# A change to a kernel

A Trainium2 kernel in Tile. Each change is traced through the code before it is run; then its result is given, and at the end why.

## The inputs

From the reference program:

~~~python
D_MODEL = 1024
BATCH = 1
SEQ = 256
DEPTH = 2
MEM_LEN = 256
HG_HEADS = 8
HG_KDIM = 128
HG_VDIM = 128
HG_QK_W = HG_HEADS * HG_KDIM
HG_WIDTH = HG_HEADS * HG_VDIM
HG_CHUNK = 64
MLA_HEADS = 8
MLA_NOPE = 64
MLA_ROPE = 32
MLA_VDIM = 64
MLA_WIDTH = MLA_HEADS * MLA_VDIM
MLA_Q_RANK = 256
MLA_KV_RANK = 128
ROPE_THETA = 10000.0
Q_BLOCK = 128
MEM_HEADS = 4
MEM_HDIM = 128
MEM_WIDTH = MEM_HEADS * MEM_HDIM
MIX_WIDTH = HG_WIDTH + MLA_WIDTH + MEM_WIDTH
IN_SIZES = (HG_QK_W, HG_QK_W, HG_WIDTH, HG_WIDTH,
            MLA_Q_RANK, MLA_KV_RANK, MLA_ROPE, MLA_WIDTH,
            MEM_WIDTH, MEM_WIDTH)
IN_WIDTH = sum(IN_SIZES)
IN_OFFSETS = tuple(int(v) for v in np.cumsum(IN_SIZES)[:-1])
DEEPNORM_ALPHA = (2 * DEPTH) ** 0.25
DEEPNORM_BETA = (8 * DEPTH) ** -0.25
RMS_EPS = 1e-6
LN_EPS = 1e-5
NEG_BIG = -1e30
DEPTH_2 = 1
MIX_WIDTH_2 = D_MODEL
ATTN_WIDTH = MIX_WIDTH_2 // 2
POOL_WIDTH = MIX_WIDTH_2 - ATTN_WIDTH
N_HEADS = 8
HEAD_DIM = ATTN_WIDTH // N_HEADS
def setup_inputs(seed=0):
    out = dict(first_inputs(seed))
    for name, value in second_inputs(seed + 1).items():
        if name != "x":
            out[name + "_2"] = value
    return out
def setup_inputs(seed=0):
    import zlib
    import numpy as np
    out = dict(_drawn_inputs(seed))
    spreads = {}
    factors = {'mem': 5.214,
     'hgrn_lb_logits': 3.47,
     'hgrn_out_norm': 7.725,
     'mla_q_norm': 8.0,
     'mla_kv_norm': 8.0,
     'w_mla_uq': 3.646,
     'w_mla_uk': 4.003,
     'w_mla_uv': 2.78,
     'w_mem_k': 5.885,
     'w_mem_v': 5.088,
     'b_ada_2': 4.083,
     'norm1_g_2': 3.833,
     'norm2_g_2': 2.785}
    for name, (base, spread) in spreads.items():
        noise = np.random.default_rng([zlib.crc32(name.encode()), seed]).standard_normal(out[name].shape)
        drawn = base * np.exp(spread * noise) if base else spread * noise
        out[name] = __import__('jax').numpy.asarray(drawn.astype(out[name].dtype))
    for name, factor in factors.items():
        out[name] = (out[name] * factor).astype(out[name].dtype)
    return out
~~~

## The kernel

This version passes the check below. Parts that the changes do not touch are left out, as marked.

~~~python
import math
import numpy as np
import concourse.bass as bass
import concourse.tile as tile
from concourse import mybir
F = mybir.dt.float32
R = mybir.dt.float32r
I32 = mybir.dt.int32
U32 = mybir.dt.uint32
AF = mybir.ActivationFunctionType
OP = mybir.AluOpType
AX = mybir.AxisListType
NOSYNC = mybir.DependencyInfo(mybir.DependencyClass.NoSync, mybir.DependencyReason.DATA)
PSUM = bass.MemoryType.PSUM
S = 256
D = 1024
NL = 2
ALPHA = (2 * NL) ** 0.25
RMS_EPS = 1e-6
LN_EPS = 1e-5
NEG = -1e30
LEVELS = (128, 64, 32, 16, 8, 4, 2, 1)
POOL_W = (2, 4, 8, 16)
KORD = (0, 1, 3, 2)
OQ, OF, OI, OG, OCQ, OMG, OMQ, OMEMG = 0, 1024, 2048, 3072, 4096, 4512, 5024, 5536
# ... lines 26 to 38 left out
        same = (p[:, None] // (2 * h)) == (p[None, :] // (2 * h))
# ... lines 40 to 63 left out
def _fm(w, c0, n):
    k = w.shape[0] // 128
    return [w[:, c:c + 256].reshape(k, 128, 256).transpose(1, 0, 2).reshape(128, -1) for c in range(c0, c0 + n, 256)]
def _tm(w, c0, n):
    k = w.shape[0] // 128
    out = []
    for c in range(c0, c0 + n, 512):
        a = w[:, c:c + 512].reshape(k, 128, 512).transpose(1, 0, 2)
        out += [a[:, j:j + 4].reshape(128, -1) for j in range(0, k, 4)]
    return out
def pack(inp):
# ... lines 75 to 79 left out
    o["pos"] = g["positions"].reshape(1, S)
    wu, wm, ws = [], [], []
    for l in range(NL):
        w = g["w_in"][l]
# ... lines 84 to 95 left out
        uq = np.concatenate([uq[..., :64].reshape(2, 128, 512), uq[..., 64:].reshape(2, 128, 256)], axis=-1)
        ws.append(np.concatenate([uq.transpose(1, 0, 2).reshape(128, 1536), g["w_mla_uk"][l], g["w_mla_uv"][l]], axis=1))
    o["wu"], o["wm"], o["ws"] = np.stack(wu), np.stack(wm), np.stack(ws)
    o["rows1"] = np.concatenate([g["hgrn_out_norm"], g["mla_q_norm"], g["mla_kv_norm"], g["ln_g"], g["ln_b"]], axis=1)
    o["lbl"] = g["hgrn_lb_logits"].reshape(2, 8, 128).transpose(2, 0, 1)
    cols = [g["c_2"].reshape(8, 128).T, g["norm1_g_2"].reshape(8, 128).T, g["norm2_g_2"].reshape(8, 128).T,
# ... lines 102 to 106 left out
    u = _fm(w2, 0, 1024) + _tm(w2, 1024, 1024)
    wo = g["w_out_2"][0].reshape(2, 4, 128, 2, 512)
    for kg in (1, 0):
        for cg in range(2):
            u.append(wo[kg, :, :, cg].transpose(1, 0, 2).reshape(128, 2048))
    u += _fm(g["peer_wq_2"][0], 0, 2048)
    o["wu2"] = np.stack(u)
    o["ws2"] = np.concatenate([g["pool_w_2"][0].transpose(1, 0, 2).reshape(128, 512),
                               g["peer_subkeys_2"][0].transpose(2, 0, 1).reshape(128, 256)], axis=1)
    pu = g["peer_u_2"][0].reshape(128, 64, 2, 8, 128)
    o["pu"] = pu.transpose(1, 4, 2, 3, 0).reshape(64, 128, 2048)
    o["pv"] = g["peer_v_2"][0].reshape(128, 64, 2048)
    return {k: np.ascontiguousarray(v) for k, v in o.items()}
class Prog:
    def __init__(self, tc, I):
        self.tc, self.nc, self.I = tc, tc.nc, I
        self.along, self.mod = [], {}
    def split(self, raw, n):
        nc = self.nc
        wh = self.wp.tile([128, 1024], R, name="wh")
        wl = self.wp.tile([128, 1024], R, name="wl")
        nc.scalar.activation(wh[:, :n], raw[:, :n], AF.Copy)
        nc.vector.tensor_tensor(wl[:, :n], raw[:, :n], wh[:, :n].bitcast(F), op=OP.subtract)
        return wh, wl
    def load(self, src, n):
        raw = self.wp.tile([128, 1024], F, name="raw")
        self.nc.sync.dma_start(raw[:, :n], src)
        return raw
    def unit(self, src, n=1024):
        return self.split(self.load(src, n), n)
    def half_units(self, src):
        for j in range(2):
            yield self.unit(src[:, j * 1024:(j + 1) * 1024])
            self.tick()
    def tick(self):
        while self.along:
            if next(self.along[0], self) is not self:
                return
            self.along.pop(0)
    def mm3(self, ps, a, b, start, stop):
        mm = self.nc.tensor.matmul
        mm(ps, a[0], b[0], start=start, stop=False)
        mm(ps, a[0], b[1], start=False, stop=False)
        return mm(ps, a[1], b[0], start=False, stop=stop)
    def feature(self, src, xt, pool=None):
        ps = self.bank([128, 2, S], pool)
        us = []
        for kg, u in enumerate(self.half_units(src)):
            us.append([t.rearrange("p (k c) -> p k c", k=4) for t in u])
        for m in range(2):
            for kg in range(2):
                for k in range(4):
                    self.mm3(ps[:, m, :], [t[:, k, m * 128:(m + 1) * 128] for t in us[kg]],
                             [t[:, k, :] for t in xt[kg]], kg == 0 and k == 0, kg == 1 and k == 3)
        return ps
    def bank(self, shape, pool=None):
        return (pool or self.pacc).tile(shape, F, name="bank")
    def token(self, srcs, xt, pool=None):
        ps = [self.bank([128, 512], pool) for _ in range(2)]
        n, last = 0, 4 * len(srcs) - 1
        for kg, src in enumerate(srcs):
            for u in self.half_units(src):
                u = [t.rearrange("p (k c) -> p k c", k=2) for t in u]
                for k in range(2):
                    for tt in range(2):
                        self.mm3(ps[tt], [t[:, n % 4, tt * 128:(tt + 1) * 128] for t in xt[kg]],
                                 [t[:, k, :] for t in u], n == 0, n == last)
                    n += 1
        return ps
    def xt_split(self, dst, ps, j):
        nc = self.nc
        nc.scalar.activation(dst[0][:, 2 * j:2 * j + 2, :], ps, AF.Copy)
        nc.vector.tensor_tensor(dst[1][:, 2 * j:2 * j + 2, :], ps, dst[0][:, 2 * j:2 * j + 2, :].bitcast(F), op=OP.subtract)
    def new_xt(self):
        return [self.xtp.tile([128, 4, S], R, name="xh"), self.xtp.tile([128, 4, S], R, name="xl")]
    def transposed(self, src):
        nc = self.nc
        dst = self.new_xt()
        for j in range(2):
            ps = self.pps.tile([128, 2, S], F, name="bank")
            for k in range(2):
                for tt in range(2):
                    nc.tensor.transpose(ps[:, k, tt * 128:(tt + 1) * 128],
                                        src[:, tt, (2 * j + k) * 128:(2 * j + k + 1) * 128], self.ident)
            self.xt_split(dst, ps, j)
        return dst
    def rstd(self, out, ss, scale, eps):
        self.nc.scalar.activation(out, ss, AF.Ln, scale=scale, bias=eps)
        self.nc.scalar.activation(out, out, AF.Exp, scale=-0.5)
    def silu_gate(self, ps, og=None):
        nc = self.nc
        gg = self.h4.tile([128, 2, 512], F, name="gg", bufs=2)
        for tt in range(2):
            g = gg[:, tt, :]
            nc.scalar.activation(g, ps[tt], AF.Exp, scale=-1.0)
            nc.vector.tensor_scalar(g, g, float(2.0 ** 62), None, op0=OP.min)
            nc.scalar.activation(g, g, AF.Ln, bias=1.0)
            nc.scalar.activation(g, g, AF.Exp, scale=-1.0)
            nc.vector.tensor_tensor(g, ps[tt], g, op=OP.mult)
            if og is not None:
                g3 = g.rearrange("p (h d) -> p h d", h=4)
                nc.vector.tensor_tensor(g3, g3, og[:, None, :].to_broadcast([128, 4, 128]), op=OP.mult)
        return gg
    def hgrn_pair(self, l, pair, psf, psq):
        nc = self.nc
        hs = slice(2 * pair, 2 * pair + 2)
        W = 2 * S
        e = self.h2.tile([128, 2, S], F, name="e")
        t2 = self.h2.tile([128, 2, S], F, name="t2")
        t3 = self.h2.tile([128, 2, S], F, name="d")
        q = self.h2.tile([128, 2, S], F, name="q")
        nc.scalar.activation(e, psf, AF.Exp, scale=-1.0)
        nc.vector.tensor_tensor(q, psq, self.oml[:, l, hs][:, :, None].to_broadcast([128, 2, S]), op=OP.mult)
        nc.vector.tensor_scalar(e, e, float(2.0 ** 62), None, op0=OP.min)
        nc.scalar.activation(t2, e, AF.Ln, bias=1.0)
# ... lines 222 to 230 left out
        at = self.h2.tile([128, 2, 3, 128], F, name="at")
        diag = at[:, :, 0:3:2, :]
        for li, half in enumerate(LEVELS + (0,)):
            if half:
                v = lambda t: t.rearrange("p (n w) -> p n w", w=2 * half)
                dt = self.h2.tile([128, W], F, name="d")
                qk = self.h2.tile([128, W], F, name="qk")
                nb = W // (2 * half)
                nc.vector.tensor_tensor(v(dt), v(b), v(b)[:, :, half - 1:half].to_broadcast([128, nb, 2 * half]), op=OP.subtract)
                nc.scalar.activation(v(dt)[:, :, half:], v(dt)[:, :, half:], AF.Exp)
                nc.scalar.activation(v(dt)[:, :, :half], v(dt)[:, :, :half], AF.Exp, scale=-1.0)
                nc.vector.tensor_tensor(v(qk)[:, :, :half], v(dt)[:, :, :half], v(kpf)[:, :, :half], op=OP.mult)
                nc.vector.tensor_tensor(v(qk)[:, :, half:], v(dt)[:, :, half:], v(qf)[:, :, half:], op=OP.mult)
                st, mv = qk, qk
            else:
                st, mv = kpf, qf
            ps = self.pph.tile([128, 2, 2, 128], F, name="bank")
# ... lines 248 to 254 left out
            if half == 128:
                nc.scalar.activation(at[:, :, 1, :], ps[:, :, 0, :], AF.Copy)
                continue
            mk = self.masks[:, li - 1, :][:, None, None, :].to_broadcast([128, 2, 2, 128])
            if half == 64:
                nc.vector.tensor_tensor(diag, ps, mk, op=OP.mult)
            else:
                nc.vector.copy_predicated(diag, mk.bitcast(I32), ps)
        return at
    def hgrn_out(self, ats, v):
        nc = self.nc
        y = self.h4.tile([128, 2, 512], F, name="y")
        for tt in range(2):
            ps = self.pph.tile([128, 4, 128], F, name="bank")
            for h in range(4):
                at = ats[h // 2]
                vs = [v[:, s, h * 128:(h + 1) * 128] for s in range(2)]
                if tt == 0:
                    nc.tensor.matmul(ps[:, h, :], at[:, h % 2, 0, :], vs[0], start=True, stop=True)
                else:
                    nc.tensor.matmul(ps[:, h, :], at[:, h % 2, 1, :], vs[0], start=True, stop=False)
                    nc.tensor.matmul(ps[:, h, :], at[:, h % 2, 2, :], vs[1], start=False, stop=True)
            sq = self.h2.tile([128, 4, 128], F, name="sq", bufs=1)
            ss = self.sm.tile([128, 4], F, name="ss")
# ... lines 279 to 281 left out
            self.rstd(ss, ss, 1.0 / 128, self.eps6)
            nc.vector.tensor_tensor(yt, ps, ss[:, :, None].to_broadcast([128, 4, 128]), op=OP.mult)
        return y
    def softmax(self, s, nh, nk, src):
        nc = self.nc
        mx = self.sm.tile([128, 4], F, name="mx")
        sm = self.sm.tile([128, 4], F, name="smx")
        nc.vector.tensor_reduce(mx[:, :nh], src, axis=AX.X, op=OP.max, negate=True)
        for h in range(nh):
            nc.scalar.activation(s[:, h, :], src[:, h, :], AF.Exp, bias=mx[:, h:h + 1], accum_out=sm[:, h:h + 1])
        nc.vector.reciprocal(sm[:, :nh], sm[:, :nh])
        return sm
    def p_transposed(self, s, nh, nk, pool):
        nc = self.nc
        kb = nk // 128
        pt = self.h2.tile([128, nh * kb, 128], F, name="pt")
        ps = self.bank([128, nh * kb, 128], pool)
        for h in range(nh):
            for k in range(kb):
                nc.tensor.transpose(ps[:, h * kb + k, :], s[:, h, k * 128:(k + 1) * 128], self.ident)
        nc.scalar.activation(pt, ps, AF.Copy)
        return pt
    def attend(self, tt, heads, nk, score, bias, v, dv, y, pools):
# ... lines 305 to 309 left out
        s = self.h2.tile([128, nh, nk], F, name="s")
        if bias is not None:
            bias(s, ps, heads, tt)
            sm = self.softmax(s, nh, nk, s)
        else:
            sm = self.softmax(s, nh, nk, ps)
        pt = self.p_transposed(s, nh, nk, pools[1])
# ... lines 317 to 322 left out
        y3 = y[:, tt, :].rearrange("p (h d) -> p h d", d=dv)[:, hs, :]
        nc.vector.tensor_tensor(y3, po, sm[:, :nh, None].to_broadcast([128, nh, dv]), op=OP.mult)
    def gated(self, y, gg):
        for tt in range(2):
            self.nc.vector.tensor_tensor(y[:, tt, :], y[:, tt, :], gg[:, tt, :], op=OP.mult)
        return self.transposed(y)
    def mla_qkv(self, l, pm, psk, rows, ws):
        nc = self.nc
        cn = self.ml.tile([128, 2, 384], F, name="cn")
        ss = self.sm.tile([128, 4], F, name="ss")
        sq = self.h2.tile([128, 384], F, name="sq", bufs=1)
# ... lines 334 to 341 left out
        cT = self.ml.tile([128, 3, S], F, name="cT")
        for k in range(3):
            ps = self.pps.tile([128, S], F, name="bank")
# ... lines 345 to 348 left out
        qn = self.ml.tile([128, 4, S], F, name="qn")
        qr = self.ml.tile([128, 2, S], F, name="qr")
        kn = self.ml.tile([128, 4, S], F, name="kn")
        v = self.ml.tile([128, 2, 512], F, name="v")
        for j in range(3):
            ps = self.pps.tile([128, 2, S], F, name="bank")
            for m in range(2):
                for k in range(2):
                    c = k * 768 + (2 * j + m) * 128
                    nc.tensor.matmul(ps[:, m, :], ws[:, c:c + 128], cT[:, k, :], start=k == 0, stop=k == 1)
            if j < 2:
                nc.scalar.activation(qn[:, 2 * j:2 * j + 2, :], ps, AF.Copy, scale=sc)
            else:
                nc.scalar.activation(qr, ps, AF.Copy, scale=sc)
        for j in range(2):
            ps = self.pps.tile([128, 2, S], F, name="bank")
            for m in range(2):
                c = 1536 + (2 * j + m) * 128
                nc.tensor.matmul(ps[:, m, :], ws[:, c:c + 128], cT[:, 2, :], start=True, stop=True)
            nc.scalar.activation(kn[:, 2 * j:2 * j + 2, :], ps, AF.Copy)
        for tt in range(2):
            ps = self.pps.tile([128, 512], F, name="bank")
            nc.tensor.matmul(ps, cT[:, 2, tt * 128:(tt + 1) * 128], ws[:, 2048:2560], start=True, stop=True)
            nc.scalar.activation(v[:, tt, :], ps, AF.Copy)
        ps = self.pps.tile([128, 2, S], F, name="bank")
        nc.tensor.matmul(ps, self.perm, qr, start=True, stop=True)
        tmp = self.h2.tile([128, 2, S], F, name="pt")
        sb = self.sin[:, None, :].to_broadcast([128, 2, S])
        cb = self.cos[:, None, :].to_broadcast([128, 2, S])
        nc.vector.tensor_tensor(tmp, ps, sb, op=OP.mult)
        nc.vector.tensor_tensor(qr, qr, cb, op=OP.mult)
        nc.vector.tensor_tensor(qr, qr, tmp, op=OP.add)
        kr0 = self.h2.tile([32, S], F, name="pt")
        nc.scalar.activation(kr0, psk, AF.Copy)
        ps = self.pps.tile([128, 2, S], F, name="bank")
        nc.tensor.matmul(ps[:, 0, :], self.rep[:32, :], kr0, start=True, stop=True)
        nc.tensor.matmul(ps[:, 1, :], self.reps[:32, :], kr0, start=True, stop=True)
        kr = self.ml.tile([128, S], F, name="kr")
        tk = self.h2.tile([128, S], F, name="pt")
# ... lines 388 to 391 left out
    def mla_attend(self, qkv):
        nc = self.nc
        qn, qr, kn, kr, v = qkv
        y = self.h4.tile([128, 2, 512], F, name="y")
        def score(ps, h, tt, nk):
            a, c = h // 2, (h % 2) * 64
            nc.tensor.matmul(ps, qn[c:c + 64, a, tt * 128:(tt + 1) * 128], kn[c:c + 64, a, :nk], start=True, stop=False)
            a, c = h // 4, (h % 4) * 32
            nc.tensor.matmul(ps, qr[c:c + 32, a, tt * 128:(tt + 1) * 128], kr[c:c + 32, :nk], start=False, stop=True)
        def bias(s, ps, heads, tt):
            n = len(heads)
            d = slice(tt * 128, (tt + 1) * 128)
            nc.vector.tensor_tensor(s[:, :, d], ps[:, :, d], self.causal[:, None, :].to_broadcast([128, n, 128]), op=OP.add)
            if tt:
                nc.vector.tensor_copy(s[:, :, :128], ps[:, :, :128])
# ... lines 407 to 410 left out
    def mem_attend(self, mq, mk, mv):
        nc = self.nc
        y = self.h4.tile([128, 2, 512], F, name="y")
        def score(ps, h, tt, nk):
            nc.tensor.matmul(ps, mq[:, h, tt * 128:(tt + 1) * 128], mk[:, h, :], start=True, stop=True)
        for tt in range(2):
            for h0 in (0, 2):
                self.attend(tt, [h0, h0 + 1], 256, score, None, mv, 128, y, [self.pps] * 3)
        return y
    def mem_kv(self, l):
        nc, I = self.nc, self.I
        mt = []
        for kg in range(2):
            t = self.new_xt()
            raw = self.load(I["memT"][:, 4 * kg:4 * kg + 4, :].rearrange("p k t -> p (k t)"), 1024)
            f = [a.rearrange("p k t -> p (k t)") for a in t]
            nc.scalar.activation(f[0], raw, AF.Copy)
            nc.vector.tensor_tensor(f[1], raw, f[0].bitcast(F), op=OP.subtract)
            mt.append(t)
        mk = self.ml.tile([128, 4, S], F, name="mk")
        mv = self.ml.tile([128, 2, 512], F, name="mv")
        for j in range(2):
            ps = self.feature(I["wu"][l, j], mt, self.pps)
            nc.scalar.activation(mk[:, 2 * j:2 * j + 2, :], ps, AF.Copy)
        ps = self.token([I["wu"][l, 2], I["wu"][l, 3]], mt, self.pps)
        for tt in range(2):
            nc.scalar.activation(mv[:, tt, :], ps[tt], AF.Copy)
        return mk, mv
    def misc(self, l, xt):
        ps = [self.pacc.tile([128, 512], F, name="bank") for _ in range(2)]
        pk = self.pacc.tile([32, S], F, name="bank")
        us = []
        for kg in range(2):
            for j in range(2):
                u = self.unit(self.I["wm"][l, kg][:, j * 832:(j + 1) * 832], 832)
                u = [t[:, :832].rearrange("p (k c) -> p k c", k=2) for t in u]
                for k in range(2):
                    n = 4 * kg + 2 * j + k
                    for tt in range(2):
                        self.mm3(ps[tt][:, :384], [t[:, n % 4, tt * 128:(tt + 1) * 128] for t in xt[kg]],
                                 [t[:, k, :384] for t in u], n == 0, n == 7)
                    self.mm3(pk, [t[:, k, 384:416] for t in u], [t[:, n % 4, :] for t in xt[kg]], n == 0, n == 7)
        return ps, pk
    def layer(self, l, x, xt, mem):
        nc, I = self.nc, self.I
        W = I["wu"][l]
        rows = self.h4.tile([128, 512], F, name="rowsa", bufs=1)
        nc.sync.dma_start(rows, I["rows1"][l:l + 1, 0:512].to_broadcast([128, 512]))
        ws = self.ml.tile([128, 2560], F, name="ws")
        nc.sync.dma_start(ws, I["ws"][l])
        lnr = self.ml.tile([128, 2, 1024], F, name="lnr")
        nc.sync.dma_start(lnr.rearrange("p a b -> p (a b)"), I["rows1"][l:l + 1, 512:2560].to_broadcast([128, 2048]))
        pm, pk = self.misc(l, xt)
        qkv = self.mla_qkv(l, pm, pk, rows, ws)
        n = 4
        ats, vs, gs, ys = [], [], [], {}
        def pair(j):
            nonlocal n
            pf = self.feature(W[n], xt)
            pq = self.feature(W[n + 1], xt)
            n += 2
            ats.append(self.hgrn_pair(l, j, pf, pq))
        def tok():
            nonlocal n
            n += 2
            return self.token([W[n - 2], W[n - 1]], xt)
        def values():
            pi = tok()
            v = self.h4.tile([128, 2, 512], F, name="hv", bufs=1)
            for tt in range(2):
                nc.scalar.activation(v[:, tt, :], pi[tt], AF.Copy)
            vs.append(v)
# ... lines 483 to 488 left out
        pair(2)
        ys[0] = self.gated(y0, gs[0])
        values()
        pair(3)
        y1 = self.hgrn_out(ats[2:], vs[1])
        mq = self.ml.tile([128, 4, S], F, name="mq")
        for j in range(2):
            ps = self.feature(W[n], xt)
            n += 1
            nc.scalar.activation(mq[:, 2 * j:2 * j + 2, :], ps, AF.Copy, scale=1.0 / math.sqrt(128))
        y3 = self.mem_attend(mq, mem[0], mem[1])
        gs.append(self.silu_gate(tok(), rows[:, 0:128]))
        ys[1] = self.gated(y1, gs[1])
        ys[3] = self.gated(y3, self.silu_gate(tok()))
        ys[2] = self.gated(y2, self.silu_gate(tok()))
        nxt = None
        self.along += [self.ada(p, self.h4, "y") for p in ((0, 4) if l == 0 else (1, 2))]
        po = [[self.pacc.tile([128, 512], F, name="bank") for _ in range(2)] for _ in range(2)]
        for i, kg in enumerate(KORD):
            if i == 2 and l + 1 < NL:
                nxt = self.mem_kv(l + 1)
            for cg in range(2):
                for j, u in enumerate(self.half_units(W[n])):
                    u = [t.rearrange("p (k c) -> p k c", k=2) for t in u]
                    for k in range(2):
                        for tt in range(2):
                            self.mm3(po[tt][cg], [t[:, 2 * j + k, tt * 128:(tt + 1) * 128] for t in ys[kg]],
                                     [t[:, k, :] for t in u], i == 0 and j == 0 and k == 0, i == 3 and j == 1 and k == 1)
                n += 1
        for tt in range(2):
            xs = x[:, tt, :]
            st = self.sm.tile([128, 2, 6], F, name="bst")
            ag = self.sm.tile([128, 2], F, name="bag")
            for cg in range(2):
                c = slice(cg * 512, (cg + 1) * 512)
                nc.vector.scalar_tensor_tensor(xs[:, c], xs[:, c], float(ALPHA), po[tt][cg], op0=OP.mult, op1=OP.add)
                nc.vector.bn_stats(st[:, cg, :], xs[:, c])
            nc.vector.bn_aggr(ag, st.rearrange("p a b -> p (a b)"))
            self.rstd(ag[:, 1:2], ag[:, 1:2], 1.0, self.eps5)
            nc.vector.scalar_tensor_tensor(xs, xs, ag[:, 0:1], lnr[:, 0, :], op0=OP.subtract, op1=OP.mult)
            nc.vector.scalar_tensor_tensor(xs, xs, ag[:, 1:2], lnr[:, 1, :], op0=OP.mult, op1=OP.add)
        return nxt
    def x_transposed(self, x):
        return [self.transposed(x[:, :, kg * 512:(kg + 1) * 512]) for kg in range(2)]
    def setup(self, cp, c0):
        nc, I = self.nc, self.I
        ca = cp.tile([128, 1540], F, name="ca")
        nc.sync.dma_start(ca, I["ca"][:, 128:1668])
        self.ident = c0.tile([128, 128], F, name="ident")
        nc.sync.dma_start(self.ident, I["ca"][:, 0:128])
        self.rep, self.reps = ca[:, 0:128], ca[:, 128:256]
        self.perm, self.causal = ca[:, 256:384], ca[:, 384:512]
        self.masks = ca[:, 512:1536].rearrange("p (m t) -> p m t", m=8)
        cols = ca[:, 1536:1540]
        eps = c0.tile([128, 2], F, name="eps")
# ... lines 544 to 546 left out
        self.smask = cp.tile([128, 2 * S], F, name="smask")
        nc.vector.memset(self.smask, 1.0)
        nc.vector.memset(self.smask[:, 0:2 * S:S], 0.0)
        pi_ = self.h2.tile([128, S], I32, name="pi_", tag="e")
        nc.sync.dma_start(pi_, I["pos"].to_broadcast([128, S]))
        ang = self.h2.tile([128, S], F, name="ang", tag="q")
        nc.vector.tensor_copy(ang, pi_)
        nc.vector.tensor_scalar(ang, ang, cols[:, 0:1], None, op0=OP.mult)
        self.cos = cp.tile([128, S], F, name="cos")
        self.sin = cp.tile([128, S], F, name="sin")
        tmp = self.h2.tile([128, S], F, name="tmpr", tag="t2")
# ... lines 558 to 576 left out
        self.tc.add_manual_dep(self.pin.ins, last.ins.name, NOSYNC, reason="the set is loaded behind the sines")
        nc.vector.tensor_scalar(self.sin, self.sin, cols[:, 1:2], None, op0=OP.mult)
        lg = cp.tile([128, 2, 8], F, name="lg")
        nc.sync.dma_start(lg, I["lbl"])
        mx = cp.tile([128, 8], F, name="lgm")
        nc.vector.tensor_tensor(mx, lg[:, 0, :], lg[:, 1, :], op=OP.max)
        nc.vector.tensor_tensor(lg, lg, mx[:, None, :].to_broadcast([128, 2, 8]), op=OP.subtract)
        ex = nc.scalar.activation(lg, lg, AF.Exp)
        self.tc.add_manual_dep(ex.ins, self.pin.ins.name, NOSYNC, reason="the set holds both functions")
        nc.vector.tensor_tensor(mx, lg[:, 0, :], lg[:, 1, :], op=OP.add)
        nc.vector.reciprocal(mx, mx)
        nc.vector.tensor_tensor(lg, lg, mx[:, None, :].to_broadcast([128, 2, 8]), op=OP.mult)
        self.lb = cp.tile([128, 2, 8], F, name="lb")
        self.oml = cp.tile([128, 2, 8], F, name="oml")
# ... lines 591 to 593 left out
        nc.vector.tensor_scalar(self.oml, self.lb, -1.0, 1.0, op0=OP.mult, op1=OP.add)
    def ada_setup(self, mo):
        nc, I = self.nc, self.I
        self.c2 = mo.tile([128, 76], F, name="c2")
        nc.sync.dma_start(self.c2, I["cols2"])
        sc = mo.tile([128, 8], F, name="sc")
        c = self.c2[:, 0:8]
        nc.scalar.activation(sc, c, AF.Exp, scale=-1.0)
        nc.vector.tensor_scalar(sc, sc, float(2.0 ** 62), None, op0=OP.min)
        nc.scalar.activation(sc, sc, AF.Ln, bias=1.0)
        nc.scalar.activation(sc, sc, AF.Exp, scale=-1.0)
        nc.vector.tensor_tensor(sc, sc, c, op=OP.mult)
        self.sc = sc
        self.mcol = mo.tile([128, 48], F, name="mcol")
        self.ones = mo.tile([128, 1], F, name="ones")
        nc.vector.memset(self.ones, 1.0)
    def ada(self, part, pool, tag):
        nc, I = self.nc, self.I
        acc = pool.tile([128, 1024], F, name="macc", tag=tag)
        for k in range(8):
            raw = self.load(I["wada"][part, k], 1024)
            if k == 0:
                nc.vector.tensor_scalar(acc, raw, self.sc[:, 0:1], None, op0=OP.mult)
            else:
                nc.vector.scalar_tensor_tensor(acc, raw, self.sc[:, k:k + 1], acc, op0=OP.mult, op1=OP.add)
            if k < 7:
                yield
        ps = self.pps.tile([128, 8], F, name="bank")
        for n in range(8):
            nc.tensor.matmul(ps[:, n:n + 1], acc[:, n * 128:(n + 1) * 128], self.ones, start=True, stop=True)
        c = slice(8 * part, 8 * part + 8)
        nc.vector.tensor_tensor(self.mcol[:, c], ps, self.c2[:, 28 + 8 * part:36 + 8 * part], op=OP.add)
        if part in (1, 4):
            g = self.c2[:, 8:16] if part == 1 else self.c2[:, 16:24]
            nc.vector.tensor_scalar(self.mcol[:, c], self.mcol[:, c], 1.0, None, op0=OP.add)
            nc.vector.tensor_tensor(self.mcol[:, c], self.mcol[:, c], g, op=OP.mult)
        self.mod[part] = self.mcol[:, c]
        yield
    def rows_of(self, col, pool, name):
        nc = self.nc
        row = pool.tile([128, 1024], F, name=name, bufs=1)
        for h in range(2):
            ps = self.pps.tile([128, 4, 128], F, name="bank")
            for n in range(4):
                nc.tensor.matmul(ps[:, n, :], col[:, 4 * h + n:4 * h + n + 1].to_broadcast([128, 128]), self.ident, start=True, stop=True)
            nc.scalar.activation(row[:, h * 512:(h + 1) * 512], ps.rearrange("p a b -> p (a b)"), AF.Copy)
        return row
    def norm_transposed(self, x, scale, shift, pool, tmp):
        nc = self.nc
        ss = self.sm.tile([128, 2], F, name="nss")
        xn = tmp.tile([128, 2, D], F, name="xn")
        for tt in range(2):
            nc.scalar.activation(xn[:, tt, :], x[:, tt, :], AF.Square, accum_out=ss[:, tt:tt + 1])
            self.rstd(ss[:, tt:tt + 1], ss[:, tt:tt + 1], 1.0 / D, self.eps6)
            nc.vector.tensor_scalar(xn[:, tt, :], x[:, tt, :], ss[:, tt:tt + 1], None, op0=OP.mult)
        out = []
        for kg in range(2):
            dst = [pool.tile([128, 4, S], R, name=f"{n}{kg}") for n in ("nh", "nl")]
            for j in range(2):
                ps = self.pps.tile([128, 2, S], F, name="bank")
                for k in range(2):
                    f = 4 * kg + 2 * j + k
                    for tt in range(2):
                        nc.tensor.transpose(ps[:, k, tt * 128:(tt + 1) * 128], xn[:, tt, f * 128:(f + 1) * 128], self.ident)
                t = tmp.tile([128, 2, S], F, name="nt", bufs=2)
                for k in range(2):
                    f = 4 * kg + 2 * j + k
                    nc.scalar.activation(t[:, k, :], ps[:, k, :], AF.Identity, scale=scale[:, f:f + 1], bias=shift[:, f:f + 1])
                self.xt_split(dst, t, j)
            out.append(dst)
        return out
    def dilated(self, hp, qT, kT, v):
        nc = self.nc
        y = hp.tile([128, 2, 512], F, name="y2")
        def score(ps, h, tt, nk):
            a, c = h // 2, (h % 2) * 64
            nc.tensor.matmul(ps, qT[c:c + 64, a, tt * 128:(tt + 1) * 128], kT[c:c + 64, a, :nk], start=True, stop=True)
        def bias(s, ps, heads, tt):
            c = slice(128, 384) if tt else slice(0, 128)
            nc.vector.tensor_tensor(s, ps, self.alibi[:, heads[0]:heads[1] + 1:2, c], op=OP.add)
        for tt in range(2):
            for h in (0, 1, 4, 5):
                self.attend(tt, [h, h + 2], (tt + 1) * 128, score, bias, v, 64, y, [self.pacc, self.pph, self.pps])
        return y
    def block2(self, x):
        nc, I, tc = self.nc, self.I, self.tc
        W = I["wu2"]
        with tc.tile_pool(name="b2", bufs=1) as bp:
            self.h2 = bp
            cb = bp.tile([128, 2816], F, name="cb")
            nc.sync.dma_start(cb, I["cb"][:, 0:2816])
            band = cb[:, 0:2048].rearrange("p (g s t) -> p g s t", g=4, s=2)
            dist, lcnt = cb[:, 2048:2432], cb[:, 2432:2816]
            self.alibi = bp.tile([128, 8, 384], F, name="alibi")
            for h in range(8):
                nc.vector.scalar_tensor_tensor(self.alibi[:, h, :], dist, -float(2.0 ** -(h + 1)), lcnt, op0=OP.mult, op1=OP.add)
            wp = bp.tile([128, 512], F, name="wpool")
            nc.sync.dma_start(wp, I["ws2"][:, 0:512])
            ht = self.norm_transposed(x, self.mod[1], self.mod[0], bp, bp)
            qT = bp.tile([128, 4, S], F, name="q2")
            kT = bp.tile([128, 4, S], F, name="k2")
            for j in range(4):
                ps = self.feature(W[j], ht)
                nc.scalar.activation((qT, kT)[j // 2][:, 2 * (j % 2):2 * (j % 2) + 2, :], ps, AF.Copy, scale=0.125 if j < 2 else 1.0)
            v = bp.tile([128, 2, 512], F, name="v2")
            u = bp.tile([128, 2, 512], F, name="u2")
            for dst, j in ((v, 4), (u, 6)):
                ps = self.token([W[j], W[j + 1]], ht)
                for tt in range(2):
                    nc.scalar.activation(dst[:, tt, :], ps[tt], AF.Copy)
            ya = self.dilated(bp, qT, kT, v)
            yp = [bp.tile([128, 4, S], R, name=n) for n in ("yph", "ypl")]
            for j in range(2):
                ps = self.pps.tile([128, 2, S], F, name="bank")
                for g in range(2):
                    for s in range(2):
                        nc.tensor.matmul(ps[:, g, :], u[:, s, (2 * j + g) * 128:(2 * j + g + 1) * 128], band[:, 2 * j + g, s, :],
                                         start=s == 0, stop=s == 1)
                mx = bp.tile([128, 2, S], F, name="mixed", bufs=2)
                nc.scalar.activation(mx, ps, AF.Copy)
                ps = self.pps.tile([128, 2, S], F, name="bank")
                for g in range(2):
                    nc.tensor.matmul(ps[:, g, :], wp[:, (2 * j + g) * 128:(2 * j + g + 1) * 128], mx[:, g, :], start=True, stop=True)
                mx = bp.tile([128, 2, S], F, name="mixed", bufs=2)
                nc.vector.tensor_tensor(mx, ps, self.c2[:, 24 + 2 * j:26 + 2 * j][:, :, None].to_broadcast([128, 2, S]), op=OP.mult)
                self.xt_split(yp, mx, j)
            self.xtp = bp
            yt = {0: self.transposed(ya), 1: yp}
            g1 = self.rows_of(self.mod[2], bp, "g1")
            po = [[self.pacc.tile([128, 512], F, name="bank") for _ in range(2)] for _ in range(2)]
            n = 8
            for i, kg in enumerate((1, 0)):
                for cg in range(2):
                    for j, w in enumerate(self.half_units(W[n])):
                        w = [t.rearrange("p (k c) -> p k c", k=2) for t in w]
                        for k in range(2):
                            for tt in range(2):
                                self.mm3(po[tt][cg], [t[:, 2 * j + k, tt * 128:(tt + 1) * 128] for t in yt[kg]],
                                         [t[:, k, :] for t in w], i == 0 and j == 0 and k == 0, i == 1 and j == 1 and k == 1)
                    n += 1
            for tt in range(2):
                for cg in range(2):
                    c = slice(cg * 512, (cg + 1) * 512)
                    t = bp.tile([128, 512], F, name="res", bufs=2)
                    nc.vector.tensor_tensor(t, po[tt][cg], g1[:, c], op=OP.mult)
                    nc.vector.tensor_tensor(x[:, tt, c], x[:, tt, c], t, op=OP.add)
    def topk(self, vals, idx, src, nseg):
        v = self.nc.vector
        for g in range(nseg):
            for r in range(2):
                c = slice(8 * r, 8 * r + 8)
                v.max(out=vals[:, g, c], in_=src[:, g, :])
                v.max_index(out=idx[:, g, c], in_max=vals[:, g, c], in_values=src[:, g, :])
                if r == 0:
                    v.match_replace(out=src[:, g, :], in_to_replace=vals[:, g, c], in_values=src[:, g, :], imm_value=-3.0e38)
    def route(self, tp, s, tt, iota, sel):
        nc = self.nc
        sv = tp.tile([128, 16, 16], F, name="sv")
        si = tp.tile([128, 16, 16], U32, name="si")
        self.topk(sv, si, s, 16)
        sif = tp.tile([128, 16, 16], F, name="sif")
        nc.vector.tensor_copy(sif, si)
        cand = tp.tile([128, 8, 16, 16], F, name="cand")
        nc.vector.tensor_tensor(cand, sv[:, 0:16:2, :, None].to_broadcast([128, 8, 16, 16]),
                                sv[:, 1:16:2, None, :].to_broadcast([128, 8, 16, 16]), op=OP.add)
        tv = tp.tile([128, 8, 16], F, name="tv")
        tpos = tp.tile([128, 8, 16], U32, name="tpos")
        self.topk(tv, tpos, cand.rearrange("p h a b -> p h (a b)"), 8)
        out = tp.tile([128, 3, 128], F, name="out3")
        gate = out[:, 2, :].rearrange("p (h k) -> p h k", h=8)
        nc.vector.tensor_tensor(gate, tv, tv[:, :, 0:1].to_broadcast([128, 8, 16]), op=OP.subtract)
        nc.scalar.activation(gate, gate, AF.Exp)
        z = tp.tile([128, 8], F, name="z")
        nc.vector.tensor_reduce(z, gate, axis=AX.X, op=OP.add)
        nc.vector.reciprocal(z, z)
        nc.vector.tensor_tensor(gate, gate, z[:, :, None].to_broadcast([128, 8, 16]), op=OP.mult)
        ab = tp.tile([128, 2, 128], U32, name="ab")
        pf = tpos.rearrange("p h k -> p (h k)")
        nc.vector.tensor_scalar(ab[:, 0, :], pf, 4, None, op0=OP.logical_shift_right)
        nc.vector.tensor_scalar(ab[:, 1, :], pf, 15, None, op0=OP.bitwise_and)
        abf = tp.tile([128, 2, 128], F, name="abf")
        nc.vector.tensor_copy(abf, ab)
        eq = tp.tile([128, 128, 16], F, name="eq")
        for p in range(2):
            nc.vector.tensor_tensor(eq, abf[:, p, :, None].to_broadcast([128, 128, 16]),
                                    iota[:, None, 0:16].to_broadcast([128, 128, 16]), op=OP.is_equal)
            e4 = eq.rearrange("p (h k) c -> p h k c", h=8)
            nc.vector.tensor_tensor(e4, e4, sif[:, p:16:2, None, :].to_broadcast([128, 8, 16, 16]), op=OP.mult)
            nc.vector.tensor_reduce(out[:, p, :], eq, axis=AX.X, op=OP.add)
        ps = self.pph.tile([128, 3, 128], F, name="bank")
# ... lines 784 to 786 left out
    def peer(self, x, O):
        nc, I, tc = self.nc, self.I, self.tc
        W = I["wu2"]
        NJ = 128
        with tc.tile_pool(name="pa", bufs=1) as pa:
            iota = pa.tile([128, 128], F, name="iota")
            nc.sync.dma_start(iota, I["cb"][:, 2816:2944])
            sel = pa.tile([128, 3, S], F, name="sel")
            bufs = [pa.tile([128, NJ // 2, S], F, name="ga0")]
            hp = tc.alloc_tile_pool(name="hp", bufs=1, side="right")
            tp = tc.alloc_tile_pool(name="tp", bufs=1, side="right")
            ht = self.norm_transposed(x, self.mod[4], self.mod[3], hp, tp)
            sk = tp.tile([128, 2, 128], F, name="sk")
            nc.sync.dma_start(sk.rearrange("p a b -> p (a b)"), I["ws2"][:, 512:768])
            s = [tp.tile([128, 16, 128], F, name=f"s{t}") for t in range(2)]
            for hh in range(4):
                qs = []
                for h in (2 * hh, 2 * hh + 1):
                    ps = self.feature(W[12 + h], ht)
                    q = tp.tile([128, 2, S], F, name="pq", bufs=2)
                    nc.scalar.activation(q, ps, AF.Copy)
                    qs.append(q)
                for tt in range(2):
                    ps = self.pph.tile([128, 4, 128], F, name="bank")
# ... lines 811 to 813 left out
            def hidden(j2):
                ps = self.pps.tile([128, 2, S], F, name="bank")
                for jj in range(2):
                    u = [t.rearrange("p (k i) -> p k i", k=8) for t in self.unit(I["pu"][j2][:, jj * 1024:(jj + 1) * 1024])]
                    for k in range(8):
                        self.mm3(ps[:, jj, :], [t[:, k, :] for t in u], [t[:, k % 4, :] for t in ht[k // 4]], k == 0, k == 7)
                b = bufs[j2 // 32]
                nc.scalar.activation(b[:, 2 * (j2 % 32):2 * (j2 % 32) + 2, :], ps, AF.Gelu)
# ... lines 822 to 826 left out
            with tc.tile_pool(name="pb", bufs=1) as pb:
                bufs.append(pb.tile([128, NJ // 2, S], F, name="ga1"))
                for j2 in range(32, 64):
                    hidden(j2)
                oh = tc.alloc_tile_pool(name="oh", bufs=2, side="right")
                for g in range(S // 4):
                    t0 = slice(4 * g, 4 * g + 4)
                    a = oh.tile([128, 4, 128], F, name="oa")
                    b = oh.tile([128, 4, 128], F, name="ob")
                    ib = iota[:, None, :].to_broadcast([128, 4, 128])
                    nc.vector.tensor_tensor(a, ib, sel[:, 0, t0, None].to_broadcast([128, 4, 128]), op=OP.is_equal)
                    nc.vector.tensor_tensor(b, ib, sel[:, 1, t0, None].to_broadcast([128, 4, 128]), op=OP.is_equal)
                    ps = self.pacc.tile([128, 4, 128], F, name="bank")
                    for t in range(4):
                        nc.scalar.activation(a[:, t, :], a[:, t, :], AF.Copy, scale=sel[:, 2, 4 * g + t:4 * g + t + 1])
                        nc.tensor.matmul(ps[:, t, :], a[:, t, :], b[:, t, :], start=True, stop=True)
                    for hb in range(2):
                        d = bufs[hb][:, :, t0]
                        nc.vector.tensor_tensor(d, d, ps[:, :, hb * 64:(hb + 1) * 64].rearrange("p t j -> p j t"), op=OP.mult)
                oh.release()
                hp.release()
                with tc.tile_pool(name="vp", bufs=2, side="right") as vp:
                    po = [[self.pacc.tile([128, 512], F, name="bank") for _ in range(2)] for _ in range(2)]
                    self.along = [self.ada(5, vp, "res")]
                    for j2 in range(64):
                        ga = bufs[j2 // 32][:, 2 * (j2 % 32):2 * (j2 % 32) + 2, :]
                        gh = vp.tile([128, 2, S], R, name="gh")
                        gl = vp.tile([128, 2, S], R, name="gl")
                        nc.scalar.activation(gh, ga, AF.Copy)
                        nc.vector.tensor_tensor(gl, ga, gh.bitcast(F), op=OP.subtract)
                        for jj in range(2):
                            w = self.unit(I["pv"][:, j2, jj * 1024:(jj + 1) * 1024])
                            self.tick()
                            for tt in range(2):
                                for cg in range(2):
                                    self.mm3(po[tt][cg], [t[:, jj, tt * 128:(tt + 1) * 128] for t in (gh, gl)],
                                             [t[:, cg * 512:(cg + 1) * 512] for t in w], j2 == 0 and jj == 0, j2 == 63 and jj == 1)
                    g2 = self.rows_of(self.mod[5], vp, "g2")
                    fg = vp.tile([128, D], F, name="fg", bufs=1)
                    nc.sync.dma_start(fg, I["rows2"][0:1, 2048:3072].to_broadcast([128, D]))
                    for tt in range(2):
                        t = vp.tile([128, D], F, name="res")
                        for cg in range(2):
                            c = slice(cg * 512, (cg + 1) * 512)
                            nc.vector.tensor_tensor(t[:, c], po[tt][cg], g2[:, c], op=OP.mult)
                        nc.vector.tensor_tensor(t, t, x[:, tt, :], op=OP.add)
                        ss = self.sm.tile([128, 2], F, name="nss")
                        nc.scalar.activation(x[:, tt, :], t, AF.Square, accum_out=ss[:, 0:1])
                        self.rstd(ss[:, 0:1], ss[:, 0:1], 1.0 / D, self.eps6)
                        nc.vector.scalar_tensor_tensor(t, t, ss[:, 0:1], fg, op0=OP.mult, op1=OP.mult)
                        nc.sync.dma_start(O["out"][tt * 128:(tt + 1) * 128, :], t)
def body(tc, I, O, stop=None):
    nc = tc.nc
    p = Prog(tc, I)
    with tc.tile_pool(name="c0", bufs=1) as c0, tc.tile_pool(name="wp", bufs=3) as wp, \
            tc.tile_pool(name="pacc", bufs=4, space=PSUM) as pacc, tc.tile_pool(name="pps", bufs=2, space=PSUM) as pps, \
            tc.tile_pool(name="pph", bufs=2, space=PSUM) as pph, \
            tc.tile_pool(name="xp", bufs=1) as xp, tc.tile_pool(name="sm", bufs=4) as sm:
        p.wp, p.pacc, p.pps, p.pph, p.sm = wp, pacc, pps, pph, sm
        x = xp.tile([128, 2, D], F, name="x")
        with tc.tile_pool(name="mo", bufs=1) as mo:
            with tc.tile_pool(name="cp", bufs=1) as cp, tc.tile_pool(name="xtp", bufs=4) as xtp, tc.tile_pool(name="h4", bufs=3) as h4, \
                    tc.tile_pool(name="h2", bufs=2) as h2, tc.tile_pool(name="ml", bufs=1) as ml:
                p.xtp, p.h4, p.h2, p.ml = xtp, h4, h2, ml
                nc.sync.dma_start(x, I["x"])
                p.setup(cp, c0)
                p.ada_setup(mo)
                p.along = [p.ada(3, h4, "y")]
                mem = p.mem_kv(0)
                for l in range(NL):
                    mem = p.layer(l, x, p.x_transposed(x), mem)
                    if stop == l + 1:
                        nc.sync.dma_start(O["out"].rearrange("(a p) d -> p a d", p=128), x)
                        return
            p.block2(x)
            if stop == 3:
                nc.sync.dma_start(O["out"].rearrange("(a p) d -> p a d", p=128), x)
                return
            p.peer(x, O)
def kernel(**inputs):
    import concourse.bacc as bacc
    from concourse.bass_utils import run_bass_kernel_spmd
    nc = bacc.Bacc("TRN2", target_bir_lowering=False, num_devices=1)
    arrays, args = {}, {}
    for name, a in pack(inputs).items():
        arrays[f"in_{name}_dram"] = a
        args[name] = nc.dram_tensor(f"in_{name}_dram", a.shape, mybir.dt.from_np(a.dtype), kind="ExternalInput").ap()
    out = nc.dram_tensor("out_0_dram", (S, D), F, kind="ExternalOutput").ap()
# ... lines 915 to 919 left out
~~~

## The check

Each version is built for the chip and then run in the instruction-level simulator with its race detector on. The run must end, and the outputs must be finite and agree with the reference within bounds. A version can fail by a data race, a semaphore race, a deadlock, NaN or inf, wrong values, a read of memory that it has not written, or a refusal by the build. The simulator fills memory that was never written with NaN and refuses most reads of bytes that still belong to an earlier tile. Tile gives a tile its slot at its first write; tiles of one tag take their slots in the order in which the code first writes them, while other ready work may be reordered; a deadlock over slots is found when the kernel is built.

## Change 1, to the kernel above

~~~diff
--- before.py
+++ after.py
@@ -120,7 +120,7 @@
 class Prog:
     def __init__(self, tc, I):
         self.tc, self.nc, self.I = tc, tc.nc, I
-        self.along, self.mod = [], {}
+        self.along, self.mod, self.ticks = [], {}, 0
     def split(self, raw, n):
         nc = self.nc
         wh = self.wp.tile([128, 1024], R, name="wh")
@@ -139,9 +139,10 @@
             yield self.unit(src[:, j * 1024:(j + 1) * 1024])
             self.tick()
     def tick(self):
-        while self.along:
-            if next(self.along[0], self) is not self:
-                return
+        self.ticks += 1
+        if self.ticks % 2:
+            return
+        if self.along and next(self.along[0], self) is self:
             self.along.pop(0)
     def mm3(self, ps, a, b, start, stop):
         mm = self.nc.tensor.matmul
@@ -458,10 +459,10 @@
         nc.sync.dma_start(rows, I["rows1"][l:l + 1, 0:512].to_broadcast([128, 512]))
         ws = self.ml.tile([128, 2560], F, name="ws")
         nc.sync.dma_start(ws, I["ws"][l])
-        lnr = self.ml.tile([128, 2, 1024], F, name="lnr")
-        nc.sync.dma_start(lnr.rearrange("p a b -> p (a b)"), I["rows1"][l:l + 1, 512:2560].to_broadcast([128, 2048]))
         pm, pk = self.misc(l, xt)
         qkv = self.mla_qkv(l, pm, pk, rows, ws)
+        lnr = self.ml.tile([128, 2, 1024], F, name="lnr", tag="ws")
+        nc.sync.dma_start(lnr.rearrange("p a b -> p (a b)"), I["rows1"][l:l + 1, 512:2560].to_broadcast([128, 2048]))
         n = 4
         ats, vs, gs, ys = [], [], [], {}
         def pair(j):
@@ -502,7 +503,10 @@
         ys[3] = self.gated(y3, self.silu_gate(tok()))
         ys[2] = self.gated(y2, self.silu_gate(tok()))
         nxt = None
-        self.along += [self.ada(p, self.h4, "y") for p in ((0, 4) if l == 0 else (1, 2))]
+        if l == 0:
+            self.along = [self.ada0]
+        else:
+            self.along = [self.ada(2, self.h4)]
         po = [[self.pacc.tile([128, 512], F, name="bank") for _ in range(2)] for _ in range(2)]
         for i, kg in enumerate(KORD):
             if i == 2 and l + 1 < NL:
@@ -515,6 +519,7 @@
                             self.mm3(po[tt][cg], [t[:, 2 * j + k, tt * 128:(tt + 1) * 128] for t in ys[kg]],
                                      [t[:, k, :] for t in u], i == 0 and j == 0 and k == 0, i == 3 and j == 1 and k == 1)
                 n += 1
+        self.drain()
         for tt in range(2):
             xs = x[:, tt, :]
             st = self.sm.tile([128, 2, 6], F, name="bst")
@@ -607,9 +612,9 @@
         self.mcol = mo.tile([128, 48], F, name="mcol")
         self.ones = mo.tile([128, 1], F, name="ones")
         nc.vector.memset(self.ones, 1.0)
-    def ada(self, part, pool, tag):
+    def ada(self, part, pool):
         nc, I = self.nc, self.I
-        acc = pool.tile([128, 1024], F, name="macc", tag=tag)
+        acc = pool.tile([128, 1024], F, name="macc", bufs=1)
         for k in range(8):
             raw = self.load(I["wada"][part, k], 1024)
             if k == 0:
@@ -629,6 +634,14 @@
             nc.vector.tensor_tensor(self.mcol[:, c], self.mcol[:, c], g, op=OP.mult)
         self.mod[part] = self.mcol[:, c]
         yield
+    def ada_parts(self, parts, pool):
+        for part in parts:
+            yield from self.ada(part, pool)
+    def drain(self):
+        for g in self.along:
+            for _ in g:
+                pass
+        self.along = []
     def rows_of(self, col, pool, name):
         nc = self.nc
         row = pool.tile([128, 1024], F, name=name, bufs=1)
@@ -690,6 +703,7 @@
             wp = bp.tile([128, 512], F, name="wpool")
             nc.sync.dma_start(wp, I["ws2"][:, 0:512])
             ht = self.norm_transposed(x, self.mod[1], self.mod[0], bp, bp)
+            self.along = [self.ada_parts((3, 4), bp)]
             qT = bp.tile([128, 4, S], F, name="q2")
             kT = bp.tile([128, 4, S], F, name="k2")
             for j in range(4):
@@ -719,6 +733,7 @@
                 self.xt_split(yp, mx, j)
             self.xtp = bp
             yt = {0: self.transposed(ya), 1: yp}
+            self.drain()
             g1 = self.rows_of(self.mod[2], bp, "g1")
             po = [[self.pacc.tile([128, 512], F, name="bank") for _ in range(2)] for _ in range(2)]
             n = 8
@@ -847,7 +862,7 @@
                 hp.release()
                 with tc.tile_pool(name="vp", bufs=2, side="right") as vp:
                     po = [[self.pacc.tile([128, 512], F, name="bank") for _ in range(2)] for _ in range(2)]
-                    self.along = [self.ada(5, vp, "res")]
+                    self.along = [self.ada(5, vp)]
                     for j2 in range(64):
                         ga = bufs[j2 // 32][:, 2 * (j2 % 32):2 * (j2 % 32) + 2, :]
                         gh = vp.tile([128, 2, S], R, name="gh")
@@ -865,7 +880,7 @@
                     fg = vp.tile([128, D], F, name="fg", bufs=1)
                     nc.sync.dma_start(fg, I["rows2"][0:1, 2048:3072].to_broadcast([128, D]))
                     for tt in range(2):
-                        t = vp.tile([128, D], F, name="res")
+                        t = vp.tile([128, D], F, name="res", bufs=1)
                         for cg in range(2):
                             c = slice(cg * 512, (cg + 1) * 512)
                             nc.vector.tensor_tensor(t[:, c], po[tt][cg], g2[:, c], op=OP.mult)
@@ -891,8 +906,10 @@
                 nc.sync.dma_start(x, I["x"])
                 p.setup(cp, c0)
                 p.ada_setup(mo)
-                p.along = [p.ada(3, h4, "y")]
+                p.ada0 = p.ada_parts((0, 1), h4)
+                p.along = [p.ada0]
                 mem = p.mem_kv(0)
+                p.along = []
                 for l in range(NL):
                     mem = p.layer(l, x, p.x_transposed(x), mem)
                     if stop == l + 1:
~~~

### Trace

1. The diff in order, without judgement.
   - `__init__`: adds the counter `self.ticks`.
   - `tick`: advances only on even counts, one `next` per call, and pops an exhausted generator.
   - `layer`: `lnr` moves behind `mla_qkv` and takes tag `ws` in pool `ml` (bufs=1).
   - `layer`: `along` becomes `[self.ada0]` for l=0 and `[self.ada(2, self.h4)]` for l=1, with `self.drain()` after the output projection.
   - `ada`: loses its tag, so `macc` gets its own tag with bufs=1.
   - `ada_parts` and `drain` are new.
   - `block2`: runs parts 3 and 4 with `macc` in `bp`, and drains before `rows_of`.
   - `peer`: runs part 5 in `vp`; `res` gets bufs=1.
   - `body`: parts 0 and 1 start in `mem_kv(0)`, then `along` is emptied.

2. How many steps does one part take? For k=0..6 `ada` does `if k < 7: yield`, seven yields. The eighth `next` runs k=7, the eight matmuls, the `mcol` writes and `self.mod[part] = ...`, then the last `yield`. So eight advances complete a part, and `ada_parts` over two parts has 16 yields. `yield from` passes None up, so `next(..., self) is self` holds only on exhaustion.

3. Are mod[0] and mod[1] written before `block2` reads them?
   - `feature` makes 2 ticks through `half_units`, and `token` with two sources makes 4. `mem_kv(0)` makes 2+2+4 = 8 ticks, so 4 advances (ticks 2, 4, 6, 8): part 0, k=0..3.
   - `p.along = []` drops the list, but `p.ada0` keeps the generator suspended.
   - Every printed tick source in layer 0 adds an even number, so parity stays even; `misc` calls `unit` and never ticks.
   - In the projection, i=0 and i=1 give 8 ticks: yields 5 to 8, and part 0 ends. `mem_kv(1)` gives 4 advances: part 1, k=0..3. Then i=2 and i=3 give 4 more: part 1 ends.
   - Lines left out in `layer` could change the parity, but `drain` exhausts whatever is left, so both entries exist.

4. Layer 1: 16 ticks give 8 advances of part 2, and `drain` closes the rest. mod[2] is stored in `mcol`, which lives in pool `mo`; `p.block2(x)` and `p.peer(x, O)` are indented inside that `with`. `c2`, `sc` and `ones` live there too, so the later parts read live bytes.

5. Can a suspended part hold something that others need?
   - Between yields only `acc` is live; each `raw` is consumed by the VectorE instruction that follows its load.
   - `acc` of part 0 stays through layer 0 under tag `macc`, which no other tile uses, so the `y` ring of three loses a user.
   - Part 1's first write waits for part 0's eight matmuls, which precede it in the code and need nothing of part 1. No cycle.

6. PSUM: `pps` has two banks, and `token` in `mem_kv` holds both. Does a part's `ps` land there?
   - By step 3, part 0 ends on the eighth tick of the projection, before `mem_kv(1)`; part 1 ends on the last one, after the `mv` copies are written in the code.
   - During `mem_kv(0)` and `mem_kv(1)` the advances are only k=0..3, which touch no PSUM. The third-bank demand does not arise on the counted parity.
   - Each `ps[:, n:n + 1]` is one matmul with start and stop, so no accumulation group remains open. The Trainium skill's PSUM page says a start clears written bits over the bank but not data, so the earlier columns keep their values.

7. Does `lnr` overwrite `ws` too early?
   - The printed readers of `ws` are the matmuls in `mla_qkv` (columns to 2560). `mla_qkv` returns before `lnr`'s DMA is written in the code, and Tile makes the slot's new writer wait for the earlier tile's release.
   - `lnr` is 2·1024·4 = 8192 bytes in a slot of 10240. All 2048 columns are written by its DMA, and the LayerNorm reads only those.
   - The order on the slot is ws(0), lnr(0), ws(1), lnr(1). ws(1)'s write needs the LayerNorm reads of layer 0, all earlier in the code.
   - Could a DMA waiting on the SP queue close a cycle? lnr(0) waits for matmuls whose inputs (`ws`, `rows`, the `wm` units) are loaded by earlier DMAs. ws(1) waits for layer 0's end, whose weights and `mem_kv(1)` loads are also earlier. It closes. Whether the left-out lines of `layer` read `ws` again cannot be seen.

8. First-phase space: `macc` adds 4096 bytes, and sharing the `ws` slot removes 8192. It shrinks.

9. `block2`: `along` is set after `norm_transposed`. Four features give 8 ticks and two tokens give 8, so 16 ticks make 8 advances and part 3 ends on the last token tick. Those features and tokens accumulate in `pacc`, so `pps` is free for the part's `ps`. `drain` then runs part 4 whole. Its `macc` write waits only for part 3's matmuls, and its `pps` bank follows banks whose readers are already in the code. `along` is emptied, so the projection's ticks advance nothing.
   - mod[2] is read by `rows_of` and was made in layer 1; mod[3] and mod[4] are read by `peer` afterwards.
   - Part 4 multiplies by `self.c2[:, 16:24]`, as its branch requires.
   - Space: the printed tiles of `bp` with `macc` come to about 112 KB, plus 36864 bytes of `wp`, 8192 of `x` and small tiles. That is far below 208 KiB.

10. `peer`: before the `vp` loop `along` is empty, and 128 ticks give 64 advances, more than the 9 needed to finish and pop part 5. mod[5] is thus set before `rows_of(self.mod[5], vp, "g2")`. `macc` (4096) plus one `res` (4096) equals the former two-slot `res`. With bufs=1, the second `t` waits for the output DMA of the first; that DMA needs nothing of the second `t`. The waits are generated from the tile's release, so the slot is not overwritten under the DMA.

11. New operands: none changes engine or memory kind. `acc` remains fp32 in SBUF as VectorE output and stationary operand, and no call to `ada` retains a third argument.

12. Weighing: no fault was met. The riskiest new access is the `lnr` DMA into the `ws` slot, closed by its place after `qkv = self.mla_qkv(l, pm, pk, rows, ws)` and the release wait. The next is the split generator, closed by `self.drain()`. The forecast is a pass, with small doubt for the left-out lines of `layer` and slot scheduling.

Verdict before the run: it passes the check (chance of passing: 91 in 100).

### Result

The version passed the check.

## Why change 1 passed

A near version deadlocked:

~~~text
DeadlockException: Deadlock detected!
Tile lnr_3249 (needed by I-3250, InstDMACopy from kernel.py::463) is waiting for a slot of tag 'lnr' (without tag= or offset=, a tile's tag is its name) of pool 'ml' (bufs=1); all of that tag's slots are held by lnr_422.
Tile y_2222 (needed by I-2245, InstTensorTensor from kernel.py::325) is waiting for a slot of tag 'y' (without tag= or offset=, a tile's tag is its name) of pool 'h4' (bufs=3); all of that tag's slots are held by macc_186, y_2068, y_848.
[cut]
~~~

From that version to this one (the hunks that bear on the fault; 5 others are left out):

~~~diff
--- before.py
+++ after.py
@@ -460,8 +460,8 @@
         ws = self.ml.tile([128, 2560], F, name="ws")
         nc.sync.dma_start(ws, I["ws"][l])
-        lnr = self.ml.tile([128, 2, 1024], F, name="lnr")
-        nc.sync.dma_start(lnr.rearrange("p a b -> p (a b)"), I["rows1"][l:l + 1, 512:2560].to_broadcast([128, 2048]))
         pm, pk = self.misc(l, xt)
         qkv = self.mla_qkv(l, pm, pk, rows, ws)
+        lnr = self.ml.tile([128, 2, 1024], F, name="lnr", tag="ws")
+        nc.sync.dma_start(lnr.rearrange("p a b -> p (a b)"), I["rows1"][l:l + 1, 512:2560].to_broadcast([128, 2048]))
         n = 4
         ats, vs, gs, ys = [], [], [], {}
@@ -613,7 +613,7 @@
         self.ones = mo.tile([128, 1], F, name="ones")
         nc.vector.memset(self.ones, 1.0)
-    def ada(self, part, pool, tag):
+    def ada(self, part, pool):
         nc, I = self.nc, self.I
-        acc = pool.tile([128, 1024], F, name="macc", tag=tag)
+        acc = pool.tile([128, 1024], F, name="macc", bufs=1)
         for k in range(8):
             raw = self.load(I["wada"][part, k], 1024)
@@ -907,5 +907,5 @@
                 p.setup(cp, c0)
                 p.ada_setup(mo)
-                p.ada0 = p.ada_parts((0, 1), h4, "y")
+                p.ada0 = p.ada_parts((0, 1), h4)
                 p.along = [p.ada0]
                 mem = p.mem_kv(0)
~~~

The easiest place to break is the accumulator of part 0, which `p.ada0` leaves half done. `mem_kv(0)` makes 8 ticks, so 4 of its 8 advances run; `p.along = []` then suspends it until the output projection of layer 0. Its slot in `h4` stays held throughout.

The near version gave that tile tag "y" through `p.ada0 = p.ada_parts((0, 1), h4, "y")`. Pool `h4` has bufs=3, and when `mem_attend` first writes its y, those of `mla_attend` and the second `hgrn_out` are still ungated. Three y tiles plus the accumulator need four slots. The message shows this: `y_2222` waits while `macc_186, y_2068, y_848` hold the ring (which y is which is likely). `macc_186` is released only after its matmuls, which part 0 reaches in the first half of the projection, where `ys[0]` and `ys[1]` are read. The transposes for `ys[1]` and those matmuls take `pps` banks first written after those of `mem_attend`, one of which waits for the missing y slot (this chain is inferred from the code). The wait on `lnr_422` is likely downstream: the LayerNorm that reads it also follows the projection.

Here `name="macc", bufs=1` with no tag keeps the three slots for y. In the original kernel one advance per tick finished part 3 within the 8 ticks of `mem_kv(0)`, before any y.

The deciding rule, that tiles of one tag share bufs slots, comes from the code and the message. `tag="ws"` drops lnr's own 8192-byte slot; macc adds 4096.

The trace in hindsight. The forecast was right. Step 5 decided it: the held accumulator leaves the "y" ring. It did not count the ring's need, three y tiles at the call of `mem_attend`, and step 12 ranked the `lnr` slot and the generator's drain above it. One phrase of step 5 is false: "under tag `macc`, which no other tile uses". In `h4` the accumulators of parts 1 and 2 use that tag too; no y tile does. The tick counts recount: 8 in `mem_kv(0)`, 16 per projection in `layer`, 16 in `block2` before its drain, 128 in the `vp` loop. The pass settles the doubt about left-out readers of `ws` and the tick parity in the simulator's build and run; the chip was not run.

To carry over. When a generator is suspended while holding a tile, count the tag's live tiles over the whole suspension, and check that what releases the held tile does not need a tile waiting for that same tag.
